# A change to a kernel

A Trainium2 kernel in raw Bass. Each change is traced through the code before it is run; then its result is given, and at the end why.

## The inputs

From the reference program:

~~~python
D_MODEL = 1024
BATCH = 1
SEQ = 512
DEPTH = 1
CHUNK = 64
Q_BLOCK = 128
MIX_WIDTH = D_MODEL
POOL_WIDTH = MIX_WIDTH // 2
POOL_WINDOWS = (2, 4, 8, 16)
POOL_GROUPS = len(POOL_WINDOWS)
POOL_GROUP_DIM = POOL_WIDTH // POOL_GROUPS
ATTN_WIDTH = MIX_WIDTH - POOL_WIDTH
DIFF_HEAD_DIM = 64
V_HEAD_DIM = 2 * DIFF_HEAD_DIM
N_DIFF_HEADS = ATTN_WIDTH // V_HEAD_DIM
IN_WIDTH = POOL_WIDTH + 3 * ATTN_WIDTH
D_FF = 2816
CONV_WIDTH = 3
ROPE_THETA = 10000.0
EPS = 1e-6
PLE_DIM = 256
ATT_HEADS = 8
ATT_HEAD_DIM = 64
KV_LATENT = 128
IDX_HEADS = 8
IDX_HEAD_DIM = 64
TOPK_MAX = 256
ATT_SCALE = ATT_HEAD_DIM ** -0.5
IDX_W_SCALE = (IDX_HEADS ** -0.5) * (IDX_HEAD_DIM ** -0.5)
REL_BUCKETS = 32
REL_MAX_DIST = 128
HG_HEADS = 4
HG_KEY_DIM = 128
HG_VAL_DIM = 128
ATT_WIDTH = ATT_HEADS * ATT_HEAD_DIM
IDX_Q_WIDTH = IDX_HEADS * IDX_HEAD_DIM
HG_KW = HG_HEADS * HG_KEY_DIM
HG_VW = HG_HEADS * HG_VAL_DIM
N_IN = sum(IN_SPLITS)
_drawn_inputs = setup_inputs
def setup_inputs(seed=0):
    out = dict(first_inputs(seed))
    for name, value in second_inputs(seed + 1).items():
        if name != "x":
            out[name + "_2"] = value
    return out
def setup_inputs(seed=0):
    import zlib
    import numpy as np
    out = dict(_drawn_inputs(seed))
    spreads = {}
    factors = {'lambda_k2': 6.949,
     'conv_b': 2.762,
     'rel_bias_2': 4.572,
     'kv_norm_g_2': 3.614,
     'kidx_norm_g_2': 3.128,
     'b_gate_2': 8.0,
     'ffn2_pre_g_2': 2.889,
     'ffn2_post_g_2': 4.305,
     'ple_pre_g_2': 18.262,
     'hgrn_lb_2': 3.087,
     'hgrn_norm_g_2': 4.877,
     'ple_post_g_2': 3.143}
    for name, (base, spread) in spreads.items():
        noise = np.random.default_rng([zlib.crc32(name.encode()), seed]).standard_normal(out[name].shape)
        drawn = base * np.exp(spread * noise) if base else spread * noise
        out[name] = __import__('jax').numpy.asarray(drawn.astype(out[name].dtype))
    for name, factor in factors.items():
        out[name] = (out[name] * factor).astype(out[name].dtype)
    return out
~~~

## The kernel

This version passes the check below. Parts that the changes do not touch are left out, as marked.

~~~python
from contextlib import ExitStack
import numpy as np
import concourse.bass as bass
from concourse import mybir
F32 = mybir.dt.float32
F32R = mybir.dt.float32r
BF16 = mybir.dt.bfloat16
I32 = mybir.dt.int32
ALU = mybir.AluOpType
ACT = mybir.ActivationFunctionType
AX_X = mybir.AxisListType.X
P = 128
T = 512
# ... lines 14 to 17 left out
QB = T // P
EPS = 1e-6
HEADS = 4
DSA_HEADS = 8
DIFF_SCALE = 64 ** -0.5
# ... lines 23 to 30 left out
LEVELS = (1, 2, 4, 8, 16, 32, 64, 128, 256)
DOWN_CHUNKS = FC // 2
SLOT = DOWN_CHUNKS * P
SLOTS = 4
# ... lines 35 to 72 left out
def spread(first_tile, end_tile, rates):
    steps, at, end = [], first_tile * DC, end_tile * DC
    for rate in rates:
        pieces, left = [], min(rate, end - at)
# ... lines 77 to 88 left out
HGRN_STEPS = HEADS * len(LEVELS)
# ... lines 90 to 94 left out
TILE = {}
# ... lines 96 to 123 left out
AUX = {}
def _aux(*name):
    AUX[name] = len(AUX)
# ... lines 127 to 202 left out
def constants():
# ... lines 204 to 213 left out
    for g, w in enumerate(WINDOWS):
        count[:, g, :] = (1.0 / np.minimum(np.arange(PAD) + 1, w)).astype(np.float32)
    tri = np.where(i[None, :] > i[:, None], np.float32(-1e38), np.float32(0)).astype(np.float32)
    masks = np.zeros((P, 8, P), np.int32)
    masks[:, 0, :] = np.eye(P, dtype=np.int32)
    for l in range(7):
        b = LEVELS[l]
        s, t = i[:, None], i[None, :]
        masks[:, l + 1, :] = (s // (2 * b) == t // (2 * b)) & (s % (2 * b) < b) & (t % (2 * b) >= b)
    resets = np.ones((P, 3, T), np.float32)
    for n, seg in enumerate((64, 128, 256)):
        resets[:, n, ::seg] = 0.0
    return {"c_ident": ident, "c_ones": np.ones((P, P), np.float32), "c_rot": rot, "c_onehot": onehot[:32],
            "c_count": count.reshape(P, -1), "c_tri": tri, "c_masks": masks.reshape(P, -1),
            "c_resets": resets.reshape(P, -1)}
# ... lines 229 to 236 stand in the diff
        base = (nc.sbuf_base + 31) // 32 * 32
        arena_bytes = (nc.sbuf_usable_end - base) // 32 * 32 - 64
        ctx.enter_context(nc.sbuf_tensor("arena", [P, arena_bytes // 4], F32))
        limit = base + arena_bytes
        def placer(start, end):
            at = [start]
# ... lines 243 to 268 left out
        chunk = keep("chunk", [P, 2, T])
# ... lines 270 to 354 left out
        masks = r3("masks", [P, 8, P], I32)
        resets = r3("resets", [P, 3, T])
        hq = r3("hq", [P, 2, T])
        hf = r3("hf", [P, 2, T])
        r3 = placer(after_scores, after_steps)
        hk = r3("hk", [P, 2, T])
        run = [r3("run0", [P, 3, T])]
# ... lines 362 to 364 left out
        diff = r3("diff", [P, 2, T])
        decay = r3("decay", [P, 2, T])
        qk = r3("qk", [P, 2, T])
        pair_d = r3("pair_d", [P, 2, T])
# ... lines 369 to 382 left out
        def aux_bank(*name):
            return bank[BANKS + AUX[name] % AUX_BANKS]
# ... lines 385 to 397 left out
        def aux_sem(*name):
            return aux_free[AUX[name] % AUX_BANKS]
        def aux_read(*name):
            return aux_sem(*name), AUX[name] // AUX_BANKS + 1
# ... lines 402 to 410 left out
        aux_ready = sem("aux_ready")
        aux_free = [sem(f"aux_free{i}") for i in range(AUX_BANKS)]
        head_ready = sem("head_ready")
# ... lines 414 to 462 left out
        k_ready = sem("k_ready")
        diff_ready = sem("diff_ready")
        decay_ready = sem("decay_ready")
        qk_ready = sem("qk_ready")
# ... lines 467 to 471 left out
        sums_ready = sem("sums_ready")
# ... lines 473 to 479 left out
        def _(sp):
            def load_unit(src, u, slot, size):
                sp.dma_start(raw[:, slot, 0:size], src).then_inc(raw_loaded[slot], 16)
            def load_stage(name):
                first, n, blocks = UNIT[name]
                src = ins["w_" + name]
# ... lines 486 to 498 left out
                if loops:
                    with sp.Fori(0, loops) as it:
                        for j in range(SLOTS):
                            u = first + straight + j
                            sp.wait_ge(unit_done, u - SLOTS + 1 + it * SLOTS)
                            unit = src[bass.ds(it * SLOTS + (straight + j), 1), :, :]
                            load_unit(unit.rearrange("u p m -> (u p) m"), u, u % SLOTS, size)
                for i in range(straight + loops * SLOTS, n):
                    u = first + i
                    sp.wait_ge(unit_done, u - SLOTS + 1)
                    load_unit(src[i], u, u % SLOTS, size)
# ... lines 510 to 524 left out
        def _(pool):
            def split_unit(u, size, it=0, per_loop=0):
                slot, half = u % SLOTS, u % SLOTS
                hi, lo, src = w_hi[:, half, 0:size], w_lo[:, half, 0:size], raw[:, slot, 0:size]
                pool.wait_ge(unit_high, u + 1 + it * per_loop)
                pool.tensor_tensor(lo, src, hi.bitcast(F32), ALU.subtract).then_inc(unit_split, 1)
# ... lines 531 to 533 left out
                if loops > 1:
                    with pool.Fori(0, loops) as it:
                        for j in range(SLOTS):
                            split_unit(first + start + j, size, it, SLOTS)
                    start += SLOTS * loops
                for i in range(start, end):
                    split_unit(first + i, size)
# ... lines 541 to 560 stand in the diff
            split_units("proj2", SLOTS, LEAD2 + 3)
            pool.wait_ge(const2_loaded, 16 * 3)
            pool.wait_ge(rstd_ready, STAT["kidx"] + 1)
            for a in range(DSA_STEPS + 4):
                if a < DSA_STEPS:
                    h, i = a // QB, a % QB
                    end, first_col = (i + 1) * P, (QB - 1 - i) * P
# ... lines 568 to 570 left out
                        pool.wait_ge(selected_ready, 3)
                    if a >= 2:
                        former = aux_read("logit", a - 2)
                        pool.wait_ge(former[0], former[1])
                    pool.tensor_tensor(bias_mask[a % 2][:, 0:end], t_bias[:, h % 2, first_col:first_col + end],
                                       score[i][:, :], ALU.add).then_inc(bias_mask_ready, 1)
# ... lines 577 to 586 stand in the diff
            def wait(pair):
                pe.wait_ge(pair[0], pair[1])
            def wait_bank(stage, i, turn=0):
                number, former = TILE[stage, i]
                if former:
                    pe.wait_ge(bank_free[number], former + turn)
            def unit_blocks(u, n, dst, chunk_at, hi, lo, first, last, it=0, per_loop=0, ready=None,
                            units=1):
                half = u % SLOTS
                pe.wait_ge(unit_split, u + 1 + it * per_loop)
                for c in range(n):
# ... lines 598 to 600 left out
                    wh, wl = w_hi[:, half, c * P:(c + 1) * P], w_lo[:, half, c * P:(c + 1) * P]
                    mm(dst[:, :], wh, hi[:, k, :], start=(first and c == 0), stop=False)
                    mm(dst[:, :], wh, lo[:, k, :], start=False, stop=False)
                    step = mm(dst[:, :], wl, hi[:, k, :], start=False, stop=(last and c == n - 1))
# ... lines 605 to 610 left out
            def fill(stage, pieces):
                for t, c0, c1 in pieces:
# ... lines 613 to 616 left out
                    for c in range(c0, c1):
                        cols = slice(c * P, (c + 1) * P)
                        wh, wl = w_hi[:, u % SLOTS, cols], w_lo[:, u % SLOTS, cols]
                        mm(dst[:, :], wh, a_hi[:, c, :], start=(c == 0), stop=False)
                        mm(dst[:, :], wh, a_lo[:, c, :], start=False, stop=False)
                        step = mm(dst[:, :], wl, a_hi[:, c, :], start=False, stop=(c == DC - 1))
# ... lines 623 to 668 left out
            def first_three(stage, split, hi=a_hi, lo=a_lo):
                first = UNIT[stage][0]
                def part(i, k):
                    if k == 0:
                        wait_bank(stage, i)
                        pe.wait_ge(unit_split, first + i + 1)
                    dst, cols = tile_bank(stage, i), slice(k * P, (k + 1) * P)
                    wh, wl = w_hi[:, (first + i) % SLOTS, cols], w_lo[:, (first + i) % SLOTS, cols]
                    mm(dst[:, :], wh, hi[:, k, :], start=(k == 0), stop=False)
                    mm(dst[:, :], wh, lo[:, k, :], start=False, stop=False)
                    step = mm(dst[:, :], wl, hi[:, k, :], start=False, stop=(k == DC - 1))
                    if k == DC - 1:
                        step.then_inc(unit_done, 1)
# ... lines 682 to 732 left out
            def down(stage, turn):
                first = UNIT[stage][0]
                with pe.Fori(0, DC // 4) as it:
                    for at, i in enumerate(DOWN_ORDER):
                        j, half = i // 2, i % 2
# ... lines 738 to 774 left out
            for a in range(ATT_STEPS + 2):
# ... lines 776 to 781 left out
                if a < ATT_STEPS:
# ... lines 783 to 786 left out
                    for n, dst in enumerate(scores):
                        rows = slice(64 * n, 64 * n + 64)
# ... lines 789 to 799 left out
                if 1 <= a <= ATT_STEPS:
# ... lines 801 to 805 left out
                    step.then_inc(aux_ready, 1)
                if a < 2:
                    dst = aux_wait("bias", a)
                    cols = slice(0, T) if a == 0 else slice(T, BIAS_COLS)
                    mm(dst[0:DSA_HEADS, 0:cols.stop - cols.start], rel[:, :], onehot[:, cols], start=True,
                       stop=True).then_inc(aux_ready, 1)
                if a in POOL_AT:
# ... lines 813 to 815 left out
                    mm(dst[:, :], pool_w[:, g, :], pool_d[:, g % 2, :], start=True, stop=True).then_inc(aux_ready, 1)
                if a >= 2:
                    b = a - 2
                    h, i = b // QB, b % QB
                    if i == 0:
                        wait_bank("attn", h)
                        wait(aux_read("vtok", h))
                    wait(aux_read("turn", b))
# ... lines 824 to 827 left out
                    if i == QB - 1:
                        step.then_inc(head_ready, 1)
# ... lines 830 to 853 left out
            for n in range(LEAD2):
# ... lines 855 to 858 left out
                for kind, m in AFTER2[n]:
# ... lines 860 to 865 left out
                    elif kind == "wturn":
# ... lines 867 to 871 left out
                        step.then_inc(aux_ready, 1)
                    elif kind == "ckvtok":
# ... lines 874 to 877 left out
                        step.then_inc(aux_ready, 1)
                    elif kind == "qlat":
                        dst = aux_wait(kind, m)
                        wait(tile_read("proj2", 7 + m // 2))
                        rows = slice(64 * (m % 2), 64 * (m % 2) + 64)
                        mm(dst[:, :], wuk[rows, m // 2, :], qa[rows, (m // 2) % 2, :], start=True,
                           stop=True).then_inc(aux_ready, 1)
                    elif kind == "vturn":
# ... lines 886 to 890 left out
                        step.then_inc(aux_ready, 1)
                    else:
# ... lines 893 to 896 left out
                        rows = slice(64 * (h % 2), 64 * (h % 2) + 64)
                        mm(dst[:, 0:(i + 1) * P], qidx[rows, h // 2, i * P:(i + 1) * P],
                           kidx[rows, 0:(i + 1) * P], start=True, stop=True).then_inc(aux_ready, 1)
            for a in range(DSA_STEPS + 4):
                if a < DSA_STEPS:
# ... lines 902 to 904 left out
                    wait(aux_read("qlat", h))
                    mm(dst[:, 0:end], qlat[:, h, i * P:end], ckv[:, 0:end], start=True,
                       stop=True).then_inc(aux_ready, 1)
                if 2 <= a < DSA_STEPS + 2:
# ... lines 909 to 914 left out
                    step.then_inc(aux_ready, 1)
                if a < DSA_STEPS + 3:
                    fill("proj2", FILL2[a])
                if 3 <= a < DSA_STEPS + 3:
                    b = a - 3
                    h, i = b // QB, b % QB
                    if i == 0:
                        wait_bank("olat", h)
                        wait(aux_read("ckvtok", 0))
                    wait(aux_read("turn2", b))
                    dst = tile_bank("olat", h)
                    for j in range(i + 1):
                        step = mm(dst[:, i * P:(i + 1) * P], ckv_tok[:, j, :],
                                  attn2_t[:, b % 2, j * P:(j + 1) * P], start=(j == 0), stop=(j == i))
                    if i == QB - 1:
                        step.then_inc(head_ready, 1)
                if a >= 11 and a % 8 == 3:
                    t = (a - 11) // 8
                    dst = aux_wait("ya", t)
                    wait(tile_read("olat", 2 * t))
                    wait(tile_read("olat", 2 * t + 1))
                    for n in range(2):
                        step = mm(dst[64 * n:64 * n + 64, :], wuv[:, 2 * t + n, :], olat[:, n, :], start=True,
                                  stop=True)
                    step.then_inc(aux_ready, 1)
# ... lines 940 to 946 stand in the diff
                dst = tile_bank("hgrn", h)
                for i in range(QB):
                    blocks = [(i, pair_d[:, s, i * P:(i + 1) * P])]
                    if i % 2:
                        blocks.append((i - 1, pair_1[:, s, i // 2, :]))
                    if i >= 2:
                        blocks += [(j, pair_2[:, s, j, (i - 2) * P:(i - 1) * P]) for j in range(2)]
                    for n, (j, pairs) in enumerate(blocks):
                        step = mm(dst[:, i * P:(i + 1) * P], v2[:, j, h, :], pairs, start=(n == 0),
                                  stop=(n == len(blocks) - 1))
                step.then_inc(head_ready, 1)
            for h in range(HEADS):
                s = h % 2
                dst = aux_wait("pair0", h)
                pe.wait_ge(k_ready, h + 1)
                for j in range(QB):
                    cols = slice(j * P, (j + 1) * P)
                    step = mm(dst[:, cols], hk[:, s, cols], hq[:, s, cols], start=True, stop=True)
                step.then_inc(aux_ready, 1)
# ... lines 966 to 981 stand in the diff
                        hgrn_out(h - 1)
                    if h and l == 8:
                        sum_head("hgrn", h - 1)
            hgrn_out(HEADS - 1)
            for i, units in [(0, 1), (2, 0), (1, 1), (3, 2)] + [(i, 1) for i in range(4, 2 * DC)]:
                first = UNIT["branch"][0]
# ... lines 988 to 991 left out
                if i == 0:
                    sum_head("hgrn", HEADS - 1)
                    aux_all_free(len(AUX))
# ... lines 995 to 1000 left out
            hidden("up3", "pre2", len(AUX))
            down("down3", 2)
            for i in range(DC):
# ... lines 1004 to 1012 left out
                for c in range(2):
                    cols = slice((2 * (i % 4) + c) * P, (2 * (i % 4) + c + 1) * P)
                    wh, wl = w_hi[:, u % SLOTS, cols], w_lo[:, u % SLOTS, cols]
                    mm(dst[:, :], wh, p_split[:, c, :], start=(c == 0), stop=False)
                    mm(dst[:, :], wh, p_split[:, 2 + c, :], start=False, stop=False)
                    step = mm(dst[:, :], wl, p_split[:, c, :], start=False, stop=(c == 1))
                step.then_inc(unit_done if i % 4 == 3 else head_ready, 1)
# ... lines 1020 to 1024 left out
        def _(act):
            fn = nc.scalar.activation
            def wait(pair):
                act.wait_ge(pair[0], pair[1])
            def unit_high_part(u, it=0, per_loop=0):
# ... lines 1030 to 1033 left out
                fn(w_hi[:, slot, 0:size], raw[:, slot, 0:size], ACT.Copy).then_inc(unit_high, 1)
# ... lines 1035 to 1052 left out
            def square(stage, k, src, made, scale=1.0):
# ... lines 1054 to 1057 left out
                fn(sq[:, q % 2, :], src, ACT.Square, scale=scale).then_inc(sq_ready, 1)
            def take_root(name, width, columns=QB):
                act.wait_ge(total_ready, SUM[name] + 1)
                fn(root[:, 0:columns], stat_bank[:, 0:columns], ACT.Sqrt, bias=prm("eps"), scale=1.0 / width).then_inc(
# ... lines 1062 to 1064 left out
            def square_head(group, h, src):
                if h >= 2:
                    act.wait_ge(head_summed, h - 1 + (3 if group == "hgrn" else 0))
                fn(sq[:, h % 2, :], src[:, h, :], ACT.Square).then_inc(head_sq, 1)
            def high(c, dst):
                act.wait_ge(chunk_ready, c + 1)
                fn(dst, chunk[:, c % 2, :], ACT.Copy).then_inc(hi_ready, 1)
            def scaled_high(g, k):
                fn(a_hi[:, k, :], x[:, k, :], ACT.Copy, scale=prm(g, k)).then_inc(hi_ready, 1)
# ... lines 1074 to 1086 left out
            def keep_branch(stage, square_stage):
                for k in range(DC):
# ... lines 1089 to 1093 left out
                    fn(y[:, k, :], tile_bank(stage, k)[:, :], ACT.Copy).then_inc(tile_sem(stage, k), 1)
            for dst, name in ((rot[:, :], "c_rot"), (pool_w[:, :, :], "pool_w"), (count[:, :, :], "c_count"),
                              (onehot[:, :], "c_onehot"), (rel[:, :], "rel")):
                src = ins[name].rearrange("p (g c) -> p g c", g=4) if name == "c_count" else ins[name]
                act.dma_start(dst, src).then_inc(const1_loaded, 16)
# ... lines 1099 to 1134 left out
            for a in range(ATT_STEPS + 2):
                if a < ATT_STEPS:
# ... lines 1137 to 1142 left out
                    for n in range(2):
                        act.wait_ge(neg_max, 2 * a + n + 1)
                        s = 2 * (a % 2) + n
                        fn(prob[:, a % 2, n, 0:end], aux_bank("score", a, n)[:, 0:end], ACT.Exp,
                           bias=small[:, 8 + s:9 + s], scale=DIFF_SCALE,
# ... lines 1148 to 1162 left out
                       ACT.Copy).then_inc(aux_sem("bias", a), 1)
# ... lines 1164 to 1197 left out
            def silu_pairs(i, it=0, per_loop=0):
                first = UNIT["up1"][0]
                for j in (i, i + 1):
# ... lines 1201 to 1207 left out
                    to = h_hi[:, bass.ds(it * per_loop + j, 1), :].rearrange("p k t -> p (k t)")
# ... lines 1209 to 1256 left out
            def load_bias(h):
                src = bias_rows[h]
# ... lines 1259 to 1261 left out
            act.wait_ge(bias_out, 16 * DSA_HEADS)
# ... lines 1263 to 1267 left out
            def keep_gate(n):
# ... lines 1269 to 1271 left out
                fn(spill_slot[s % 2][:, :], tile_bank("proj2", n)[:, :], ACT.Copy).then_inc(tile_sem("proj2", n), 1)
                wait(tile_read("proj2", n))
                act.dma_start(spill[s], spill_slot[s % 2][:, :]).then_inc(spill_out[s % 2], 16)
            for n, name in enumerate(TILES2[:LEAD2]):
# ... lines 1276 to 1291 left out
                for ev, m in AFTER2[n]:
# ... lines 1293 to 1298 left out
                    act.wait_ge(aux_ready, AUX[ev, m] + 1)
                    if ev == "ckvtok":
                        fn(ckv_tok[:, :, :], small_out.rearrange("p (j d) -> p j d", j=QB), ACT.Copy).then_inc(
                            aux_sem(ev, m), 1)
                    elif ev == "qlat":
                        fn(qlat[:, m, :], small_out, ACT.Copy, scale=ATT_SCALE).then_inc(aux_sem(ev, m), 1)
                    elif ev == "vturn":
                        fn(v2[:, :, m, :], small_out.rearrange("p (j d) -> p j d", j=QB), ACT.Copy).then_inc(
                            aux_sem(ev, m), 1)
                    else:
# ... lines 1309 to 1311 left out
                        fn(relu[:, m % 2, 0:w], small_out[:, 0:w], ACT.Relu).then_inc(aux_sem(ev, m), 1)
            def load_query(h):
                act.dma_start(hq[:, h % 2, :], spill[h]).then_inc(hq_loaded[h % 2], 16)
            def load_forget(h):
                act.dma_start(hf[:, h % 2, :], spill[8 + h]).then_inc(hf_loaded[h % 2], 16)
            def log_forget(h):
                act.wait_ge(f_ready, h + 1)
                if h >= 2:
                    act.wait_ge(sums_ready, h - 1)
                fn(logf[h % 2][:, :], hf[:, h % 2, :], ACT.Ln).then_inc(logf_ready, 1)
            for a in range(DSA_STEPS + 4):
                if 2 <= a < DSA_STEPS + 2:
                    b = a - 2
                    act.wait_ge(aux_ready, AUX["turn2", b] + 1)
                    n = (b % QB + 1) * P
                    fn(attn2_t[:, b % 2, 0:n], aux_bank("turn2", b)[:, 0:n], ACT.Copy).then_inc(
                        aux_sem("turn2", b), 1)
                if a < DSA_STEPS:
# ... lines 1330 to 1334 left out
                    fn(prob2[:, a % 2, 0:end], logit[:, a % 2, 0:end], ACT.Exp,
                       bias=small[:, 24 + a % 2:25 + a % 2],
# ... lines 1337 to 1343 left out
                if 3 <= a < DSA_STEPS + 3 and (a - 3) % QB == QB - 1:
                    h = (a - 3) // QB
                    act.wait_ge(head_ready, HEADS + h + 1)
                    if h >= 2:
                        act.wait_ge(aux_ready, AUX["ya", (h - 2) // 2] + 1)
                    fn(olat[:, h % 2, :], tile_bank("olat", h)[:, :], ACT.Copy).then_inc(tile_sem("olat", h), 1)
                if a == 4:
                    act.dma_start(resets[:, :, :], ins["c_resets"].rearrange("p (l t) -> p l t", l=3)).then_inc(
                        const3_loaded, 16)
                    act.dma_start(masks[:, :, :], ins["c_masks"].rearrange("p (l t) -> p l t", l=8)).then_inc(
# ... lines 1354 to 1362 left out
            act.wait_ge(aux_ready, AUX["ya", 3] + 1)
            for h in range(HEADS):
                act.dma_start(hg[:, h, :], spill[4 + h]).then_inc(hg_loaded, 16)
            def keep_head(h):
                act.wait_ge(head_ready, HEADS + DSA_HEADS + h + 1)
                fn(oh[:, h, :], tile_bank("hgrn", h)[:, :], ACT.Copy).then_inc(tile_sem("hgrn", h), 1)
                wait(tile_read("hgrn", h))
                square_head("hgrn", h, oh)
            def keep_far_pairs(h, m):
                if h >= 2:
                    act.wait_ge(head_ready, HEADS + DSA_HEADS + h - 1)
                act.wait_ge(aux_ready, AUX["pair", h, m] + 1)
                src = aux_bank("pair", h, m)
                if m == 7:
                    fn(pair_1[:, h % 2, :, :], src[:, 0:2 * P].rearrange("p (n t) -> p n t", n=2),
                       ACT.Copy).then_inc(aux_sem("pair", h, m), 1)
# ... lines 1379 to 1398 stand in the diff
                        for t in closed(FILL2[GAP2 + e - 3]):
                            keep_gate(t)
                    if 1 <= h < HEADS - 1 and l == 2:
                        load_query(h + 1)
                    if h == 0 and l in (2, 7):
                        act.wait_ge(k_ready, 1 + (l == 7))
# ... lines 1405 to 1413 left out
            for pieces in FILL2[GAP2 + HGRN_STEPS - 3:]:
                for t in closed(pieces):
# ... lines 1416 to 1421 left out
            act.wait_ge(aux_ready, len(AUX))
# ... lines 1423 to 1425 left out
            for t in range(4):
                act.wait_ge(chunk_ready, SPLIT["y"] + t + 1)
                fn(a_hi[:, t, :], ya[:, t, :], ACT.Copy).then_inc(hi_ready, 1)
# ... lines 1429 to 1432 left out
            def open_gates(m):
                act.wait_ge(gates_scaled, m + 1)
                for n in range(2):
                    slot = gates_in[:, 2 * (m % 2) + n, :]
                    fn(slot, slot, ACT.Sigmoid, bias=prm("b_gate", 8 * n + m)).then_inc(gates_open, 1)
# ... lines 1438 to 1457 left out
            def keep_pproj(i):
                if i % 4 == 3:
                    units_done(UNIT["pproj"][0] + i // 4 + 1)
                else:
                    act.wait_ge(head_ready, 2 * HEADS + DSA_HEADS + i - i // 4 + 1)
                fn(p_proj[:, i, :], tile_bank("pproj", i)[:, :], ACT.Copy).then_inc(tile_sem("pproj", i), 1)
# ... lines 1464 to 1493 left out
        def _(dve):
            v = nc.vector
            steps = [0]
            def step(ins_, it=0, per_loop=0):
                steps[0] += 1
                ins_.then_inc(dve_step, 1)
                dve.wait_ge(dve_step, steps[0] + (it * per_loop if per_loop else 0))
            def wait(pair):
                dve.wait_ge(pair[0], pair[1])
# ... lines 1503 to 1529 left out
            def low(c, dst, hi):
                dve.wait_ge(hi_ready, c + 1)
                v.tensor_tensor(dst, chunk[:, c % 2, :], hi.bitcast(F32), ALU.subtract).then_inc(act_ready, 1)
# ... lines 1533 to 1694 left out
            def pool_difference(t):
# ... lines 1696 to 1699 left out
                src, shift, n = pool_in[:, g % 2, :], 1, 0
                while shift < w:
                    to = pool_s[:, n % 2, :]
                    step(v.tensor_tensor(to[:, PAD:], src[:, PAD:], src[:, PAD - shift:PAD + T - shift], ALU.add))
                    src, shift, n = to, 2 * shift, n + 1
# ... lines 1705 to 1834 left out
            def hiddens(stage, turn):
                first = UNIT[stage][0]
                slots = [gate, silu]
                def pairs(at, it=0, skip=0, finish=()):
                    u0 = first + 4 * at
                    for j in range(2):
# ... lines 1841 to 1856 left out
                        v.tensor_tensor(hidden_at(h_lo, it, 2 * at + j), val[:, :],
                                        hidden_at(h_hi, it, 2 * at + j).bitcast(F32), ALU.subtract).then_inc(
# ... lines 1859 to 1889 left out
            def take_tile2(n):
# ... lines 1891 to 1898 left out
                elif kind == "qa":
                    if t >= 2:
                        dve.wait_ge(aux_ready, AUX["qlat", 2 * t - 3] + 1)
                    dst = qa[:, t % 2, :]
                elif kind == "i":
                    if t >= 2:
                        dve.wait_ge(aux_ready, AUX["vturn", t - 2] + 1)
# ... lines 1906 to 1911 left out
            def norm_keys(name):
                n, src, dst, g = {"ckv": (0, ckv_raw, ckv, "kv_norm_g"),
# ... lines 1914 to 1916 left out
                v.scalar_tensor_tensor(dst[:, :], src[:, :], prm(g), rstd[:, :], ALU.mult, ALU.mult).then_inc(
# ... lines 1918 to 1926 left out
            def index_step(s):
                i, h = IDX_STEPS[s]
                w = (i + 1) * P
                wait(aux_read("idx", s))
# ... lines 1931 to 1933 left out
                else:
                    v.scalar_tensor_tensor(score[i][:, :], relu[:, s % 2, 0:w], widx[:, i, h:h + 1],
                                           score[i][:, :], ALU.mult, ALU.add).then_inc(relu_used, 1)
                dve.wait_ge(relu_used, s + 1)
                if h == DSA_HEADS - 1:
                    step(v.tensor_tensor(score[i][:, i * P:], score[i][:, i * P:], tri[:, :], ALU.add))
                if i < QB - 1:
                    for _r in range(2):
                        top8(i + 1)
                    if h == DSA_HEADS - 1:
                        selected(i + 1)
            dve.wait_ge(const2_loaded, 16 * 3)
            for n in range(TILES2.index("gate0")):
                take_tile2(n)
                for ev, m in AFTER2[n]:
                    if ev == "spread":
                        norm_keys(m)
                    elif ev == "wturn":
                        dve.wait_ge(aux_ready, AUX["wturn", 0] + 1)
                        v.tensor_scalar(widx[:, :, :],
                                        aux_bank("wturn", 0)[:, 0:32].rearrange("p (j h) -> p j h", j=QB),
                                        IDX_W_SCALE, None, ALU.mult).then_inc(aux_sem("wturn", 0), 1)
                        wait(aux_read("wturn", 0))
                    elif ev == "idx":
# ... lines 1958 to 1962 left out
            step(v.tensor_scalar(small[:, 40:44], small[:, 36:40], -1.0, 1.0, ALU.mult, ALU.add))
            def make_forget(h):
                s = h % 2
                dve.wait_ge(hf_loaded[s], 16 * (h // 2 + 1))
                v.tensor_scalar(hf[:, s, :], hf[:, s, :], small[:, 40 + h:41 + h], small[:, 36 + h:37 + h],
                                ALU.mult, ALU.add).then_inc(f_ready, 1)
                dve.wait_ge(f_ready, h + 1)
# ... lines 1970 to 1976 stand in the diff
                dve.wait_ge(logf_ready, h + 1)
                sum_ = v.tensor_tensor_scan(run[h % 2][:, n, :], resets[:, n, :], logf[h % 2][:, :], 0.0, ALU.mult,
                                            ALU.add)
                if n == 2:
                    sum_.then_inc(sums_ready, 1)
            for a in range(DSA_STEPS + 4):
                if a < DSA_STEPS:
# ... lines 1984 to 1986 left out
                    dve.wait_ge(aux_ready, AUX["logit", a] + 1)
                    if a >= 2:
                        dve.wait_ge(exp2_done, a - 1)
                    v.tensor_tensor(logit[:, s, 0:end], aux_bank("logit", a)[:, 0:end], bias_mask[s][:, 0:end],
                                    ALU.add).then_inc(aux_sem("logit", a), 1)
# ... lines 1992 to 1995 left out
                if a < DSA_STEPS:
                    wait(aux_read("logit", a))
# ... lines 1998 to 2000 left out
                if 1 <= a <= DSA_STEPS:
                    b = a - 1
                    end, s = (b % QB + 1) * P, b % 2
                    if b >= 2:
                        dve.wait_ge(aux_ready, AUX["turn2", b - 2] + 1)
# ... lines 2006 to 2010 left out
                if a == DSA_STEPS:
# ... lines 2012 to 2014 left out
                    step(v.memset(pair_d[:, :, :], 0.0))
                if a == DSA_STEPS + 2:
                    for n in range(3):
                        make_sum(0, n)
                if a >= 11 and a % 8 == 3:
                    t = (a - 11) // 8
                    dve.wait_ge(aux_ready, AUX["ya", t] + 1)
# ... lines 2022 to 2044 stand in the diff
                size = BLOCKS_OF[u] * P
                dve.wait_ge(unit_high, u + 1)
                dve.wait_ge(unit_split, u)
                v.tensor_tensor(w_lo[:, u % SLOTS, 0:size], raw[:, u % SLOTS, 0:size],
                                w_hi[:, u % SLOTS, 0:size].bitcast(F32), ALU.subtract).then_inc(unit_split, 1)
# ... lines 2050 to 2062 stand in the diff
                    if h == 1 and l in (1, 2):
                        make_forget(1 + l)
                    if l == 4 and h + 1 < HEADS:
                        make_keys(h + 1)
                    if 5 <= l < 8 and h + 1 < HEADS:
                        make_sum(h + 1, l - 5)
            for pieces in FILL2[GAP2 + HGRN_STEPS - 4:]:
                for t in closed(pieces):
                    split_for(t)
            for t in range(4):
                dve.wait_ge(hi_ready, SPLIT["y"] + t + 1)
                v.tensor_tensor(a_lo[:, t, :], ya[:, t, :], a_hi[:, t, :].bitcast(F32), ALU.subtract).then_inc(
# ... lines 2075 to 2089 left out
            for m in range(DC):
# ... lines 2091 to 2101 left out
                v.tensor_tensor(chunk[:, c % 2, :], gated[:, 0, :], gated[:, 1, :], ALU.add).then_inc(
# ... lines 2103 to 2113 left out
            for c in range(2):
# ... lines 2115 to 2117 left out
                v.tensor_copy(chunk[:, n % 2, :], pe_in[:, c, :]).then_inc(chunk_ready, 1)
# ... lines 2119 to 2153 left out
    at = {}
# ... lines 2155 to 2157 left out
        at[name] = pos
# ... lines 2159 to 2214 left out
def kernel(**inputs):
# ... lines 2216 to 2219 left out
    ins = {name: nc.dram_tensor(f"in_{name}", a.shape, mybir.dt.from_np(a.dtype), kind="ExternalInput").ap()
           for name, a in arrays.items()}
    spill = nc.dram_tensor("spill", (28, P, T), F32, kind="Internal").ap()
    bias_rows = nc.dram_tensor("bias_rows", (DSA_HEADS, P, BIAS_COLS), F32, kind="Internal").ap()
# ... lines 2224 to 2227 left out
~~~

## The check

Each version is built for the chip and then run in the instruction-level simulator with its race detector on. The run must end, and the outputs must be finite and agree with the reference within bounds. A version can fail by a data race, a semaphore race, a deadlock, NaN or inf, wrong values, a read of memory that it has not written, or a refusal by the build. The simulator fills memory that was never written with NaN and refuses most reads of bytes that still belong to an earlier tile. The race detector takes semaphore waits and drains, with what follows from them, as order. Queue order serves between TensorE's matmuls and transposes, except in the row-tile case below; on another engine it does not order a compute instruction's write after an earlier compute instruction's read, whatever the distance. It also counts as data races, when nothing orders them, two engines on one PSUM bank and 32-partition quadrant, reads included; two matmuls from different row tiles of one tiling mode into one bank and quadrant; and two Pool instructions in which different Q7 cores both read or both write the same 16 partitions, the cores being counted from each operand's start partition. A wait on an engine's compute instruction covers its earlier compute instructions. Most reads of SBUF or PSUM bytes last written under another tensor's name are refused, padding included.

## Change 1, to the kernel above

~~~diff
--- before.py
+++ after.py
@@ -229,8 +229,15 @@
 ROUND = 12582912.0
 PI_BELOW = 3.1415925
 TURN_PARTS = (6.28125, 8117 / 2 ** 22, float(2 * np.pi - 6.28125 - 8117 / 2 ** 22))
-def decays(h, l):
-    return 12 * h + (l + 1 if l < 6 else 6 + 2 * (l - 5))
+NEAR = len(LEVELS) - 3
+def products(h, l):
+    return (len(LEVELS) - 1) * h + l
+def level_of(n):
+    return n // (len(LEVELS) - 1), n % (len(LEVELS) - 1) + 1
+def differences(h, l):
+    return (NEAR - 1) * h + l
+def difference_of(n):
+    return n // (NEAR - 1), n % (NEAR - 1) + 1
 LAST_UNIT = sum(n for _, n, _ in STAGES)
 def two_blocks(nc, ins, spill, bias_rows, out):
     with ExitStack() as ctx:
@@ -541,20 +548,18 @@
             def split_for(t):
                 u = UNIT["proj2"][0] + t + 3
                 split_unit(u, BLOCKS_OF[u] * P)
-            def make_diff(e):
-                h, l = e // len(LEVELS), e % len(LEVELS)
+            def make_diff(n):
+                h, l = difference_of(n)
                 b = LEVELS[l]
-                if l == 0:
+                if l == 1:
                     pool.wait_ge(sums_ready, h + 1)
-                if e >= 2:
-                    pool.wait_ge(decay_ready, decays((e - 2) // len(LEVELS), (e - 2) % len(LEVELS)))
-                src = run[h % 2][:, max(0, l - 6), :].rearrange("p (n c) -> p n c", c=2 * b)
-                to = diff[:, e % 2, :].rearrange("p (n c) -> p n c", c=2 * b)
+                if n >= 2:
+                    pool.wait_ge(decay_ready, products(*difference_of(n - 2)))
+                src = run[h % 2][:, 0, :].rearrange("p (n c) -> p n c", c=2 * b)
+                to = diff[:, n % 2, :].rearrange("p (n c) -> p n c", c=2 * b)
                 mid = src[:, :, b - 1:b].broadcast_to([P, T // (2 * b), b])
-                ins_ = pool.tensor_tensor(to[:, :, 0:b], mid, src[:, :, 0:b], ALU.subtract)
-                if b <= 32:
-                    ins_ = pool.tensor_tensor(to[:, :, b:2 * b], src[:, :, b:2 * b], mid, ALU.subtract)
-                ins_.then_inc(diff_ready, 1)
+                pool.tensor_tensor(to[:, :, 0:b], mid, src[:, :, 0:b], ALU.subtract)
+                pool.tensor_tensor(to[:, :, b:2 * b], src[:, :, b:2 * b], mid, ALU.subtract).then_inc(diff_ready, 1)
             split_units("proj1", 0, UNIT["proj1"][1])
             split_units("wo", 0, SLOTS)
             pool.wait_ge(unit_split, UNIT["proj2"][0] + SLOTS)
@@ -577,10 +582,8 @@
                 if a >= 3:
                     for t in closed(FILL2[a - 3]):
                         split_for(t)
-            make_diff(0)
-            for e in range(HGRN_STEPS):
-                if e + 1 < HGRN_STEPS:
-                    make_diff(e + 1)
+            for n in range(HEADS * (NEAR - 1)):
+                make_diff(n)
         @block.tensor
         def _(pe):
             mm = nc.tensor.matmul
@@ -940,7 +943,7 @@
             fill("proj2", FILL2[GAP2])
             def hgrn_out(h):
                 wait_bank("hgrn", h)
-                for l in (6, 7, 8):
+                for l in range(4, len(LEVELS)):
                     wait(aux_read("pair", h, l))
                 wait(aux_read("vturn", h))
                 s = h % 2
@@ -966,16 +969,26 @@
                 for l, b in enumerate(LEVELS):
                     e = h * len(LEVELS) + l
                     dst = aux_wait("pair", h, l)
-                    pe.wait_ge(qk_ready, e + 1)
-                    if b <= 64:
-                        pieces = [(j, j * P, P, j * P) for j in range(QB)]
-                    elif b == 128:
-                        pieces = [(0, P, P, 0), (2, 3 * P, P, P)]
+                    if l:
+                        pe.wait_ge(qk_ready, products(h, l))
+                    pairs = qk[:, products(h, l) % 2, :]
+                    if l == 0:
+                        for j in range(QB):
+                            half = slice(j * P // 2, (j + 1) * P // 2)
+                            step = mm(dst[:, half], hk[:, s, j * P:(j + 1) * P], chunk[:, s, half], start=True,
+                                      stop=True)
+                    elif b <= 64:
+                        for j in range(QB):
+                            block_ = pairs[:, j * P:(j + 1) * P]
+                            to = dst[:, j * P // 2:(j + 1) * P // 2].rearrange("p (n c) -> p n c", c=b)
+                            step = mm(to, block_, block_.rearrange("p (n c) -> p n c", c=2 * b)[:, :, b:2 * b],
+                                      start=True, stop=True)
                     else:
-                        pieces = [(0, 2 * P, 2 * P, 0), (1, 2 * P, 2 * P, 2 * P)]
-                    for j, q0, n, col in pieces:
-                        step = mm(dst[:, col:col + n], qk[:, e % 2, j * P:(j + 1) * P], qk[:, e % 2, q0:q0 + n],
-                                  start=True, stop=True)
+                        pieces = ([(0, P, P, 0), (2, 3 * P, P, P)] if b == 128 else
+                                  [(0, 2 * P, 2 * P, 0), (1, 2 * P, 2 * P, 2 * P)])
+                        for j, q0, n, col in pieces:
+                            step = mm(dst[:, col:col + n], pairs[:, j * P:(j + 1) * P], pairs[:, q0:q0 + n],
+                                      start=True, stop=True)
                     step.then_inc(aux_ready, 1)
                     fill("proj2", FILL2[GAP2 + 1 + e])
                     if h and l == 2:
@@ -1379,20 +1392,39 @@
                 else:
                     fn(pair_2[:, h % 2, :, :], src[:, :].rearrange("p (n t) -> p n t", n=2),
                        ACT.Copy).then_inc(aux_sem("pair", h, m), 1)
+            def keep_near_pairs(h, l):
+                b = LEVELS[l]
+                if h >= 2:
+                    act.wait_ge(head_ready, HEADS + DSA_HEADS + h - 1)
+                act.wait_ge(aux_ready, AUX["pair", h, l] + 1)
+                src = aux_bank("pair", h, l)[:, 0:T // 2].rearrange("p (j n c) -> p j n c", j=QB, c=b)
+                dst = pair_d[:, h % 2, :].rearrange("p (j n c) -> p j n c", j=QB, c=2 * b)
+                for n in range(P // (2 * b)):
+                    rows = slice(2 * b * n, 2 * b * n + b)
+                    kept = fn(dst[rows, :, n, b:2 * b], src[rows, :, n, :], ACT.Copy)
+                kept.then_inc(aux_sem("pair", h, l), 1)
+            def make_decay(h, l):
+                b, n = LEVELS[l], products(h, l)
+                if n > 2:
+                    act.wait_ge(qk_ready, n - 2)
+                if l < NEAR:
+                    act.wait_ge(diff_ready, differences(h, l))
+                    fn(decay[:, n % 2, :], diff[:, (differences(h, l) - 1) % 2, :], ACT.Exp).then_inc(decay_ready, 1)
+                    return
+                act.wait_ge(sums_ready, h + 1)
+                src = run[h % 2][:, l - NEAR, :].rearrange("p (n c) -> p n c", c=2 * b)
+                to = decay[:, n % 2, :].rearrange("p (n c) -> p n c", c=2 * b)
+                for m in range(T // (2 * b)):
+                    fn(to[:, m, 0:b], src[:, m, 0:b], ACT.Exp, bias=src[:, m, b - 1:b], scale=-1.0)
+                fn(to[:, :, b:2 * b], src[:, :, b:2 * b], ACT.Exp).then_inc(decay_ready, 1)
             for h in range(HEADS):
-                for l, b in enumerate(LEVELS):
+                for l in range(len(LEVELS)):
                     e = h * len(LEVELS) + l
-                    act.wait_ge(diff_ready, e + 1)
-                    if e >= 2:
-                        act.wait_ge(qk_ready, e - 1)
-                    if b <= 32:
-                        fn(decay[:, e % 2, :], diff[:, e % 2, :], ACT.Exp).then_inc(decay_ready, 1)
-                    else:
-                        split_ap = lambda ap: ap.rearrange("p (n c) -> p n c", c=2 * b)
-                        to = split_ap(decay[:, e % 2, :])
-                        fn(to[:, :, 0:b], split_ap(diff[:, e % 2, :])[:, :, 0:b], ACT.Exp).then_inc(decay_ready, 1)
-                        fn(to[:, :, b:2 * b], split_ap(run[h % 2][:, l - 6, :])[:, :, b:2 * b],
-                           ACT.Exp).then_inc(decay_ready, 1)
+                    if l:
+                        make_decay(h, l)
+                    if l == len(LEVELS) - 1:
+                        keep_near_pairs(h, 5)
+                        keep_near_pairs(h, 6)
                     if h and l in (0, 1):
                         keep_far_pairs(h - 1, 7 + l)
                     if e >= 3:
@@ -1970,7 +2002,10 @@
             def make_keys(h):
                 s = h % 2
                 dve.wait_ge(hq_loaded[s], 16 * (h // 2 + 1))
-                v.tensor_scalar(hk[:, s, :], hf[:, s, :], -1.0, 1.0, ALU.mult, ALU.add).then_inc(k_ready, 1)
+                v.tensor_scalar(hk[:, s, :], hf[:, s, :], -1.0, 1.0, ALU.mult, ALU.add)
+                odd = lambda ap: ap.rearrange("p (n c) -> p n c", c=2)[:, :, 1]
+                v.tensor_tensor(chunk[:, s, 0:T // 2], odd(hq[:, s, :]), odd(hf[:, s, :]), ALU.mult).then_inc(
+                    k_ready, 1)
                 dve.wait_ge(k_ready, h + 1)
             def make_sum(h, n):
                 dve.wait_ge(const3_loaded, 32)
@@ -2022,23 +2057,32 @@
                     step(v.tensor_copy(ya[:, t, :], aux_bank("ya", t)[:, :]))
                     dve.sem_inc(aux_sem("ya", t), 1)
                     dve.sem_inc(chunk_ready, 1)
-            def make_qk(e):
-                h, l = e // len(LEVELS), e % len(LEVELS)
-                s, b = h % 2, LEVELS[l]
+            def make_qk(h, l):
+                s, b, n = h % 2, LEVELS[l], products(h, l)
                 part = lambda ap: ap.rearrange("p (n c) -> p n c", c=2 * b)
-                dve.wait_ge(decay_ready, decays(h, l))
-                if e >= 2:
-                    dve.wait_ge(aux_ready, AUX["pair", (e - 2) // 9, (e - 2) % 9] + 1)
-                to, d = part(qk[:, e % 2, :]), part(decay[:, e % 2, :])
+                dve.wait_ge(decay_ready, n)
+                if n > 2:
+                    former, at = level_of(n - 3)
+                    dve.wait_ge(aux_ready, AUX["pair", former, at] + 1)
+                to, d = part(qk[:, n % 2, :]), part(decay[:, n % 2, :])
                 v.tensor_tensor(to[:, :, 0:b], part(hk[:, s, :])[:, :, 0:b], d[:, :, 0:b], ALU.mult)
                 v.tensor_tensor(to[:, :, b:2 * b], part(hq[:, s, :])[:, :, b:2 * b], d[:, :, b:2 * b],
                                 ALU.mult).then_inc(qk_ready, 1)
-            def keep_pairs(name, h, level):
+            def keep_own(h):
+                name = ("pair0", h)
                 dve.wait_ge(aux_ready, AUX[name] + 1)
                 view = lambda ap: ap.rearrange("p (n t) -> p n t", n=QB)
-                mask = masks[:, level:level + 1, :]
-                v.copy_predicated(view(pair_d[:, h % 2, :]), mask.broadcast_to([P, QB, P]),
+                v.copy_predicated(view(pair_d[:, h % 2, :]), masks[:, 0:1, :].broadcast_to([P, QB, P]),
                                   view(aux_bank(*name)[:, :])).then_inc(aux_sem(*name), 1)
+                wait(aux_read(*name))
+            def keep_pairs(h, l):
+                name, b = ("pair", h, l), LEVELS[l]
+                dve.wait_ge(aux_ready, AUX[name] + 1)
+                halves = lambda ap, j: ap.rearrange("p (j n c) -> p j n c", j=j, c=2 * b)[:, :, :, b:2 * b]
+                mask = halves(masks[:, l + 1, :], 1).broadcast_to([P, QB, P // (2 * b), b])
+                v.copy_predicated(halves(pair_d[:, h % 2, :], QB), mask,
+                                  aux_bank(*name)[:, 0:T // 2].rearrange("p (j n c) -> p j n c", j=QB, c=b)).then_inc(
+                    aux_sem(*name), 1)
                 wait(aux_read(*name))
             def split_for(t):
                 u = UNIT["proj2"][0] + t + 3
@@ -2050,13 +2094,14 @@
             for h in range(HEADS):
                 for l in range(len(LEVELS)):
                     e = h * len(LEVELS) + l
-                    make_qk(e)
+                    if l:
+                        make_qk(h, l)
                     if l == 1:
                         if h >= 2:
                             dve.wait_ge(head_ready, HEADS + DSA_HEADS + h - 1)
-                        keep_pairs(("pair0", h), h, 0)
-                    if l >= 2:
-                        keep_pairs(("pair", h, l - 2), h, l - 1)
+                        keep_own(h)
+                    if 2 <= l < NEAR + 1:
+                        keep_pairs(h, l - 2)
                     if e >= 2:
                         for t in closed(FILL2[GAP2 + e - 4]):
                             split_for(t)
~~~

### Trace

**Step 1. Hunks in order.**
- Helpers: `decays` goes; `NEAR` = 6, `products` = 8h+l, `differences` = 5h+l and their inverses arrive.
- Pool `make_diff`: only levels 1 to 5, from `run[h%2][:, 0]` into `diff[:, n%2]`, with `sums_ready`, `decay_ready`, `diff_ready`. Its driver runs 20 times.
- PE `hgrn_out`: waits on pairs 4 to 8.
- PE pair matmuls: level 0 takes `hk` and `chunk`; levels up to b = 64 write 256 PSUM columns.
- ACT: `keep_near_pairs`, `make_decay`, and a call for levels 5 and 6 at l = 8.
- DVE `make_keys`: also writes `chunk[:, s, 0:256]`.
- DVE `make_qk`, `keep_own`, `keep_pairs`: new counts and strided half views.
- DVE loop: `keep_pairs` only for l = 2 to 6, so levels 0 to 4.

**Step 2. Pool differences.** n = 0 is (0,1), n = 4 is (0,5), n = 5 is (1,1), n = 19 is (3,5). ACT waits `differences(h,l)` = n+1 and reads slot `(n+1-1)%2` = n%2. For n = 5, Pool waits `decay_ready` for `difference_of(3)` = (0,4), value 4, the reader of slot 1. The second write carries the increment and the ACT wait covers the first. Run 0 resets every 64 columns, and 2b is at most 64, so the values fit. Slot reuse is ordered.

**Step 3. Decay.** Each `make_decay` increments `decay_ready` once, so product n leaves value n, which `make_qk` waits for. Slot n%2 was last read by product n-2, and `act.wait_ge(qk_ready, n - 2)` closes that. Level 6 reads run 0 (reset 64), level 7 run 1 (128), level 8 run 2 (256). The first half is exp(mid - src), the second exp(src). The bias is a [P,1] SBUF operand. `sums_ready` h+1 orders the read. Rewriting `run[h%2]` for head h+2 happens at DVE (h+1, 5) and later, after a wait on `decay_ready` 8(h+1)+5, past every reader of head h.

**Step 4. qk slots.** For n = 3, `level_of(0)` = (0,1), product 1, same slot 1. For n = 9, `level_of(6)` = (0,7), product 7. For n = 32, `level_of(29)` = (3,6), product 30. The wait on that pair's `aux_ready` protects the slot from PE.

**Step 5. Level 0 without decay.** At b = 1 the even decay was exp(0) = 1 and the odd one exp(logf) = f. So the query side is hq·f at odd columns, which `make_keys` writes. PE reads 64 columns per 128 block, after `pe.wait_ge(k_ready, h + 1)`. Rewriting `chunk[:, s]` for head h+2 at (h+1, 4) follows DVE's waits on head h's pairs. `hq` for head h is awaited by `hq_loaded`. Could `load_query(h+1)` at (h,2) overwrite hq in use? ACT has just waited `qk_ready` 8h, the last product of head h-1; DVE had by then waited on `pair0`. Closed. Whether the left-out lines use `chunk` around the first `make_keys` is not printed.

**Step 6. Shapes.** For b = 32, `to` is [P,2,32] in 64 columns, and the moving side is [:, :, 32:64] of a [P,2,64] view. `keep_pairs` has views [P,4,n,b], and mask [P,1,n,b] broadcasts to [P,4,n,b]. The ACT rows start at 0 and 64, inside lane rules. PSUM columns 0:256 are exactly those written. All agree.

**Step 7. Progress.** ACT at (h,8) waits for pair (h,6), which needs qk (h,6) and DVE at l = 6. DVE at l = 5 needs `logf_ready` for the next head; the former ACT loop at l = 8 already needed qk (h,6), so that log had to be issued earlier. The lag of two steps equals that of `keep_far_pairs(h - 1, 7 + l)` at l = 0 and 1. Pair (h,7) may wait for bank release of (h,5), which comes from ACT after a decay needing only qk (h,6). No cycle shows.

**Step 8. Are the two writers of `pair_d` ordered?** Before, DVE alone wrote it. Now DVE writes `pair_d[:, h%2]` for own and levels 0 to 4, and ACT for 5 and 6. The DVE order at l = 6 is `make_qk(h, 6)`, which increments `qk_ready` to 8h+6, and then `keep_pairs(h, 4)`. ACT at l = 8 waits in `make_decay(h, 8)` for `qk_ready` 8h+6, then in `keep_near_pairs(h, 5)` for pair (h,5) on PE. The first wait covers DVE through `keep_pairs(h, 3)`, but `keep_pairs(h, 4)` comes after the increment.

**Step 9. Does PE carry the order instead?** PE's pair (h,5) waits for qk (h,5), issued before `keep_pairs(h, 4)`, and for an earlier occupant of its bank. Only a single auxiliary bank would make that pair (h,4), and the two score halves per step, taken as `scores`, speak against one bank. PE's pair (h,6) might follow the release of pair (h,4) with two banks, but ACT writes level 5 before waiting for it. Split waits concern earlier units, on the printed distances.

**Step 10. Do the bytes overlap?** `keep_pairs(h, 4)`, b = 16, addresses columns 16:32 of each 32 on all 128 partitions, so 48:64 and 112:128 among them. `keep_near_pairs(h, 5)` writes rows 0:32, columns 32:64, and rows 64:96, columns 96:128, in each block. Rows 0:32, columns 48:64 are in both operands. The level-4 mask is true there only for rows 32:48, so selected elements are disjoint and the values would survive if unselected elements are left alone. The Trainium skill does not say how a predicated copy writes unselected elements. By operand footprint it is a write against a write with no order.

**Step 11. After the last writer.** `hgrn_out` waits for 4 (all DVE writes), 5 and 6, 7 and 8. Reuse at h+2 waits on `head_ready` on both engines. Closed.

**Step 12. Weighing.** Arithmetic, counts and slots hold. The remaining fault is the unordered pair of writes to `pair_d`, DVE level 4 against ACT level 5, present on head 0 already. It counts if a predicated copy is taken as writing its whole operand, and no left-out ACT wait closes it. The forecast is a data race, with a pass possible if masks are honoured.

Verdict before the run: it fails with a data race (chance of passing: 37 in 100).

### Result

The version failed with a data race.

~~~text
RaceCondition: Single-core race (core 0)
WRITE(pair_d_138) without proper synchronization with prior op WRITE(pair_d_138) which is DVE instruction #1173, but this WRITE is only synchronized with DVE instructions through #1172.
Prior Instruction I-11109 : DVE CopyPredicated wait:S[aux_ready]>=178 out=[dt.float32@pair_d_138_set+16:[[1024, 128], [32, 16], [1, 16]]] in=[dt.int32@masks_127_set+656:[[1024, 128], [0, 4], [32, 4], [1, 16]], dt.float32@bank4_set:[[512, 128], [1, 256]]]  update:S[aux_free0]++1
Current Instruction I-7937 : ACT Activation wait:S[aux_ready]>=179 out=[dt.float32@pair_d_138_set+32:[[1024, 32], [128, 4], [1, 32]]] in=[dt.float32@bank5_set:[[512, 32], [64, 4], [1, 32]], 0, 1, 0] func=ActivationFunctionType.Copy 
~~~

## Trying a fix

Steps 8 to 10 found this: DVE #1173 is `keep_pairs(0, 4)`, columns 16:32 of each 32, releasing `aux_free0`; the ACT copy is `keep_near_pairs(0, 5)`, covered only through #1172. ACT needs the release of pair (h, 4), which orders level 6 too.

~~~diff
--- before.py
+++ after.py
@@ -1395,4 +1395,5 @@
             def keep_near_pairs(h, l):
                 b = LEVELS[l]
+                wait(aux_read("pair", h, NEAR - 2))
                 if h >= 2:
                     act.wait_ge(head_ready, HEADS + DSA_HEADS + h - 1)
~~~

The release of pair (h, 4) is carried by the predicated copy itself, so ACT writes levels 5 and 6 after all DVE writes of that head. That copy needs only PE's pair (h, 4), which stands before pair (h, 6), already awaited by ACT, so no cycle appears. The next release of that bank follows through PE. A hidden fault around the new use of `chunk`, or in the values, remains the main risk, but a pass is likelier. Chance of passing: 79 in 100.

The patched version passed the check.

The pass confirms that ACT's wait on pair (h, 4) orders the reported writes; the patched version was not run on a chip. It cures the fault and keeps the change's division of the copies between ACT and DVE; ACT's level 5 and 6 copies, and what ACT issues behind them, now come after DVE's level 4 copy. The forecast's "already awaited by ACT" is false of pair (h, 6): that wait comes later, in `keep_near_pairs(h, 6)`. ACT has by then awaited `make_qk(h, 6)`.

## Why change 1 failed

The rule, from the check's text and message, is that writes to the same memory by two engines need an order, whatever the mask selects. Before the change, on the printed lines, DVE alone wrote `pair_d` for own pairs and levels 0 to 6.

Chip harm is unclear: the elements wanted are disjoint, and whether a predicated copy rewrites unselected elements on a chip stays open.

The trace in hindsight. The forecast of a data race was right. Steps 8 to 10 decided it. Step 7 has a slip: "Pair (h,7) may wait for bank release of (h,5)". AUX 177 on `bank4` and 178 on `bank5`, with `aux_free0` for 177, fit three auxiliary banks, so (h,7) likely follows (h,4), and (h,8) follows (h,5). Step 12 names level 5 alone; level 6 (rows 0:64, columns 64:128) also overlaps level 4 at columns 80:96 and 112:128, and the wait in the patched version orders it too. The bank argument in step 9 and the use of `chunk` in step 5 rested on left-out lines. The result settles that the race detector counts a predicated copy by its whole operand.

To carry over. When some of the masked copies into a shared tile move to another engine, check that the new writer's overlapping writes are ordered after the old engine's last overlapping copy, by a direct wait or through other waits; an increment issued just before that copy does not cover it. Judge overlap by full operand, since disjoint masks did not satisfy this race detector.
